# A change to a kernel

A Trainium2 kernel in Tile. Each change is traced through the code before it is run; then its result is given, and at the end why.

## The inputs

From the reference program:

~~~python
D_MODEL = 2048
BATCH = 1
SEQ = 1024
DEPTH = 1
DEC_BATCH = 8
DEC_SEQ = 8
PAST_LEN = 8192
PAGE_SIZE = 128
W_A = D_MODEL // 2
GROUP_A = 16
N_GROUPS_A = W_A // GROUP_A
P_STATE = 64
W_B = D_MODEL // 2
N_HEADS_B = 4
DK_B = W_B // 2 // N_HEADS_B
DV_B = W_B // N_HEADS_B
GATE_RANK = 16
GATE_TAU = 16.0
CHUNK = 16
EPS = 1e-6
IN_SPLITS = (W_A, W_A, N_HEADS_B * DK_B, N_HEADS_B * DK_B, W_B, W_B, GATE_RANK, D_MODEL, D_MODEL)
SPLIT_POINTS = tuple(int(s) for s in np.cumsum(IN_SPLITS)[:-1])
IN_COLS = int(sum(IN_SPLITS))
kernel_name = "hybrid_s5_gla_adaln_step"
_first_inputs = setup_inputs
_narrow_inputs = setup_inputs
~~~

The reference program's inputs, by name, type and shape:

~~~text
x_prompt: float32 [1, 1024, 2048]
x_sample: float32 [8, 8, 2048]
c_prompt: float32 [1, 2048]
c_sample: float32 [8, 2048]
state_ssm_re: float32 [1, 8, 64, 64]
state_ssm_im: float32 [1, 8, 64, 64]
state_gla: float32 [1, 8, 4, 128, 256]
w_ada: float32 [1, 2048, 6144]
b_ada: float32 [1, 6144]
norm_gain: float32 [1, 2048]
w_in: float32 [1, 2048, 9232]
lambda_re: float32 [1, 64, 64]
lambda_im: float32 [1, 64, 64]
log_dt: float32 [1, 64]
ssm_b_re: float32 [1, 64, 64, 16]
ssm_b_im: float32 [1, 64, 64, 16]
ssm_c_re: float32 [1, 64, 16, 64]
ssm_c_im: float32 [1, 64, 16, 64]
d_skip: float32 [1, 1024]
w_glu: float32 [1, 1024, 1024]
b_glu: float32 [1, 1024]
w_gate_up: float32 [1, 16, 512]
b_gate: float32 [1, 512]
gla_norm_gain: float32 [1, 1024]
w_a_out: float32 [1, 1024, 2048]
w_b_out: float32 [1, 1024, 2048]
w_out: float32 [1, 2048, 2048]
final_norm_gain: float32 [2048]
~~~

## The kernel

This version passes the check below. Parts that the changes do not touch are left out, as marked.

~~~python
import math
from contextlib import ExitStack
import numpy as np
import concourse.bass as bass
import concourse.tile as tile
from concourse import mybir
from concourse.masks import make_identity
F32 = mybir.dt.float32
F32R = mybir.dt.float32r
U8 = mybir.dt.uint8
AF = mybir.ActivationFunctionType
ALU = mybir.AluOpType
PSUM = bass.MemoryType.PSUM
DRAM = bass.MemoryType.DRAM
P = 128
D = 2048
KT = D // P
NSEQ = 8
TS = 64
TP = 1024
T = TS + TP
CH = [(0, 320), (320, 384), (704, 384)]
FCH = [(0, 416), (416, 416), (832, 256)]
EPS = 1e-6
QK4 = 512
class Hybrid:
    def __init__(self, ctx, tc, a):
        self.ctx, self.tc, self.nc, self.a = ctx, tc, tc.nc, a
        self.steps = self.gates = iter(())
        self.ticks = (7,)
        self.bgq = tc.nc.sync
    def pool(self, name, bufs=1, space=None, ctx=None):
        kw = {} if space is None else {"space": space}
        return (ctx or self.ctx).enter_context(self.tc.tile_pool(name=name, bufs=bufs, **kw))
    def wsplit(self, src, pool=None):
        nc = self.nc
        self.nraw = getattr(self, "nraw", 0) + 1
        if pool is None or self.nraw % 2:
            raw = self.wp.tile([P, QK4], F32, tag="wraw", name="wraw", bufs=2)
        else:
            raw = pool.tile([P, QK4], F32, tag="wraw", name="wraw3", bufs=2)
        nc.sync.dma_start(raw, src)
        hi = self.wp.tile([P, QK4], F32R, tag="whi", name="whi", bufs=6)
        nc.scalar.activation(hi, raw, AF.Copy)
        lo = self.wp.tile([P, QK4], F32R, tag="wlo", name="wlo", bufs=6)
        nc.vector.tensor_tensor(lo, raw, hi.bitcast(F32), ALU.subtract)
        return hi, lo
    def wload(self, w, j, nk):
        return [self.wsplit(w[j][:, q * QK4:(q + 1) * QK4]) for q in range(nk // 4)]
    def mm3(self, ps, wq, act, k, sl, start, stop):
        nc = self.nc
        hi, lo = wq[k // 4]
        c = slice((k % 4) * P, (k % 4 + 1) * P)
        ah, al = act[k]
        nc.tensor.matmul(ps, hi[:, c], ah[:, sl], start=start, stop=False)
        nc.tensor.matmul(ps, hi[:, c], al[:, sl], start=False, stop=False)
        nc.tensor.matmul(ps, lo[:, c], ah[:, sl], start=False, stop=stop)
    def product(self, w, js, act, evict, kouter=False):
        nk = len(act)
        if kouter:
            for _ in self.product_k(w, js, act, nk, evict):
                pass
            return
        for j in js:
            wq = self.wload(w, j, nk)
            for c, (t0, n) in enumerate(CH):
                ps = self.psum(True)
                for k in range(nk):
                    self.mm3(ps[:, :n], wq, act, k, slice(t0, t0 + n), k == 0, k == nk - 1)
                    if k in self.ticks:
                        next(self.steps, None)
                evict(j, c, t0, n, ps)
                next(self.steps, None)
                next(self.gates, None)
    def product_k(self, w, js, act, nk, evict):
        if len(js) == 2:
            banks = [self.psum(i < 3) for i in range(6)]
            parts = [[(banks[3 * i + c][:, :n], t0, n) for c, (t0, n) in enumerate(CH)] for i in range(2)]
            shared = []
        else:
            banks = [self.psum(i < 4) for i in range(7)]
            parts = [[(banks[0][:, :384], 0, 384), (banks[1][:, :384], 384, 384), (banks[2][:, :320], 768, 320)]]
            parts += [[(banks[2 * i + 3], 0, 512), (banks[2 * i + 4][:, :448], 512, 448), (banks[i][:, 384:], 960, 128)] for i in range(2)]
            shared = banks[:2]
        if shared:
            zf = self.wp.tile([P, QK4], F32, tag="wraw", name="zf", bufs=2)
            self.nc.vector.memset(zf, 0.0)
            z = self.wp.tile([P, QK4], F32R, tag="whi", name="z", bufs=6)
            self.nc.scalar.activation(z, zf, AF.Copy)
            for b in shared:
                self.nc.tensor.matmul(b, z[:, :P], z, start=True, stop=False)
        for k0 in range(0, nk, 2):
            q = k0 // 4
            if k0 % 4 == 0:
                wq = [{q: self.wsplit(w[j][:, q * QK4:(q + 1) * QK4])} for j in js]
            yield
            for k in range(k0, k0 + 2):
                for i in range(len(js)):
                    for c, (ps, t0, n) in enumerate(parts[i]):
                        joint = bool(shared) and (i == 0 and c < 2 or i > 0 and c == 2)
                        self.mm3(ps, wq[i], act, k, slice(t0, t0 + n), k == 0 and not joint, k == nk - 1 and not (joint and i == 0))
        for i, j in enumerate(js):
            for c, (ps, t0, n) in enumerate(parts[i]):
                evict(j, c, t0, n, ps)
    def psum(self, main):
        if main:
            return self.pmm.tile([P, 512], F32, tag="mm", name="mm")
        return self.pbg.tile([P, 512], F32, tag="bg", name="bg")
    def rsqrt(self, out, v, tmp):
        nc = self.nc
        nc.scalar.activation(tmp, v, AF.Sqrt, bias=self.eps)
        nc.vector.reciprocal(out, tmp)
        self.newton(out, v, tmp)
    def newton(self, out, v, tmp):
        nc = self.nc
        nc.vector.tensor_tensor(tmp, out, out, ALU.mult)
        nc.vector.scalar_tensor_tensor(tmp, v, EPS, tmp, ALU.add, ALU.mult)
        nc.vector.tensor_scalar(tmp, tmp, -0.5, 1.5, ALU.mult, ALU.add)
        nc.vector.tensor_tensor(out, out, tmp, ALU.mult)
    def setup(self):
        nc, a = self.nc, self.a
        self.cp = self.pool("const")
        self.wp = self.pool("weights")
        self.ap = self.pool("acts")
        self.ep = self.pool("evict")
        self.dp = self.pool("scratch", space=DRAM)
        self.pmm = self.pool("pmm", bufs=4, space=PSUM)
        self.pbg = self.pool("pbg", bufs=4, space=PSUM)
        cp = self.cp
        self.eps = cp.tile([P, 1], F32, name="eps")
        nc.vector.memset(self.eps, EPS)
        self.ident = cp.tile([P, P], F32, name="ident")
        make_identity(nc, self.ident)
        self.eye = cp.tile([P, 32], F32, name="eye")
        nc.vector.tensor_tensor(self.eye, self.ident[:, 0:32], self.ident[:, 32:64], ALU.add)
        nc.vector.tensor_tensor(self.eye, self.eye, self.ident[:, 64:96], ALU.add)
        nc.vector.tensor_tensor(self.eye, self.eye, self.ident[:, 96:128], ALU.add)
        self.ones_d = cp.tile([P, P], F32, name="ones_d")
        nc.vector.memset(self.ones_d, 1.0 / D)
    def act(self, dt, name):
        return self.ap.tile([P, T], dt, tag="act", name=name, bufs=32)
    def ada_inputs(self):
        nc, a, cp = self.nc, self.a, self.cp
        ctile = self.wp.tile([P, QK4], F32, tag="wraw", name="ctile", bufs=2)[:, :KT * 9]
        nc.sync.dma_start(ctile, a["cT"])
        cs = self.wp.tile([P, QK4], F32, tag="wraw", name="cs", bufs=2)[:, :KT * 9]
        nc.scalar.activation(cs, ctile, AF.Silu)
        cv = cs.rearrange("p (k r) -> p k r", r=9)
        self.c32 = cp.tile([P, KT, 32], F32, name="c32")
        nc.vector.memset(self.c32, 0.0)
        nc.vector.tensor_copy(self.c32[:, :, 0:9], cv)
        self.b_ada = cp.tile([P, 48], F32, name="b_ada")
        nc.sync.dma_start(self.b_ada, a["b_ada"])
        self.mod = cp.tile([P, 48, 9], F32, name="mod")
    def ada_chunk(self, j, ps):
        nc, a = self.nc, self.a
        for k in range(0, KT, 4):
            pair = j % 8
            r = 7 - k // 4 - j // 8 * 4
            if (r + 1) * self.RAWN[pair] // 8 == r * self.RAWN[pair] // 8:
                raw = self.act(F32, "adaraw")[:, :1024]
            else:
                raw = self.adap.tile([P, 1024], F32, tag="raw", name="adaraw2", bufs=7)
            nc.sync.dma_start(raw, a["w_ada"][j][:, k * 256:(k + 4) * 256])
            self.ada_mm(ps, k, raw, 4)
        self.ada_out(j, ps)
    def ada_mm(self, ps, k0, raw, n):
        for k in range(k0, k0 + n):
            i = 32 * (k % 4)
            self.nc.tensor.matmul(ps[i:i + 32, :256], self.c32[:, k, :], raw[:, (k - k0) * 256:(k - k0 + 1) * 256],
                                  start=k < 4, stop=k >= KT - 4, tile_position=(0, i))
    def ada_out(self, j, ps):
        nc = self.nc
        m = self.wp.tile([P, 512], F32, tag="wlo", name="m", bufs=6)[:, :256]
        nc.scalar.activation(m, ps[:, :256], AF.Copy)
        for i in range(2):
            nc.tensor.transpose(ps[:, i * P:(i + 1) * P], m[:, i * P:(i + 1) * P], self.ident)
        mod = self.mod[:, 2 * j:2 * j + 2, :]
        nc.vector.tensor_reduce(mod, ps[:, :256].rearrange("p (i g r) -> p i r g", i=2, g=4)[:, :, 0:9, :], mybir.AxisListType.X, ALU.add)
        nc.vector.tensor_tensor(mod, mod, self.b_ada[:, 2 * j:2 * j + 2].unsqueeze(2).broadcast_to([P, 2, 9]), ALU.add)
    def norm_in(self):
        nc, a = self.nc, self.a
        self.x = []
        ones_32 = self.adap.tile([P, P], F32, name="ones_32")
# ... lines 185 to 197 left out
        self.rs = self.rp.tile([P, T], F32, tag="rs", name="rs")
        tmp = self.act(F32, "rt")
        for c, (t0, n) in enumerate(CH):
            part = self.ep.tile([P, 416], F32, tag="ev", name="part", bufs=3)
# ... lines 202 to 205 left out
        nc.scalar.activation(self.rs, tmp, AF.Exp, scale=-0.5)
        for c, (t0, n) in enumerate(CH):
            self.newton(self.rs[:, t0:t0 + n], pss[c][:, :n], tmp[:, t0:t0 + n])
    def modulate(self, k):
# ... lines 210 to 212 left out
        A = ep.tile([P, 9], F32, tag="modA", name="modA", bufs=2)
        nc.vector.tensor_scalar(A, self.mod[:, 16 + k, :], 1.0, gain, ALU.add, ALU.mult)
        B = self.mod[:, k, 8:9]
# ... lines 216 to 223 left out
        hi, lo = self.act(F32R, "hh"), self.act(F32R, "hl")
# ... lines 225 to 229 left out
    NPAR = 37
    RAWN = (7, 0, 2, 3, 4, 4, 5, 6)
    def s5_setup(self):
        nc, a = self.nc, self.a
        V = nc.vector
        self.s5par = self.dp.tile([P, 64, self.NPAR], F32, name="s5par")
        self.kd = [self.dp.tile([P, 240], F32, name=f"kd{u}") for u in range(16)]
        self.sgn = self.cp.tile([P, 2], F32, name="sgn")
# ... lines 238 to 242 left out
        with ExitStack() as ctx:
            sp = self.pool("s5setup", ctx=ctx)
            n = [0]
            def new(m):
                n[0] += 1
                return sp.tile([P, m * 64], F32, tag=f"s{n[0]}", name=f"s{n[0]}")
# ... lines 249 to 252 left out
            zero = sp.tile([P, 112], F32, name="zero")
# ... lines 254 to 258 left out
            MAGIC = 1.5 * 2.0 ** 23
            e1, e2, e3 = new(2), new(2), new(2)
            ei = sp.tile([P, 128], mybir.dt.int32, name="ei")
# ... lines 262 to 326 left out
            par = sp.tile([P, 64, self.NPAR], F32, name="par")
# ... lines 328 to 364 left out
    def s5_load(self, u):
        nc, a, sp = self.nc, self.a, self.sp
        self.par = sp.tile([P, 4, self.NPAR], F32, tag="par", name="par", bufs=2)
        nc.gpsimd.dma_start(self.par, self.s5par[:, 4 * u:4 * u + 4, :])
        self.bc = sp.tile([P, 4, 4, 16], F32, tag="bc", name="bc")
        nc.gpsimd.dma_start(self.bc, a["s5bc"][u])
    def s5_tables_a(self, u):
        nc, a, sp = self.nc, self.a, self.sp
        V = nc.vector
        mul, add, sub = ALU.mult, ALU.add, ALU.subtract
        par, bc = self.par, self.bc
        bn, bs, cn, cs = (bc[:, i] for i in range(4))
        def col(i):
            return par[:, :, i:i + 1].broadcast_to([P, 4, 16])
        bb32 = sp.tile([P, 4, 32], F32, tag="bb", name="bb")
        V.memset(bb32[:, :, 16:32], 0.0)
        bb = bb32[:, :, 0:16]
        bw = sp.tile([P, 4, 16], F32, tag="bw", name="bw")
        bt = sp.tile([P, 576], F32, tag="w1", name="bt", bufs=2)[:, :64].rearrange("p (g h) -> p g h", h=16)
# ... lines 384 to 390 left out
        def outer(out, pr, pi, n, x, y, op):
            sh = [P, 4, n, 16]
            t = sp.tile([P, 576], F32, tag="w1", name="w1", bufs=2)[:, :64 * n].rearrange("p (g t h) -> p g t h", g=4, h=16)
            V.tensor_tensor(out, pr.unsqueeze(3).broadcast_to(sh), x.unsqueeze(2).broadcast_to(sh), mul)
            V.tensor_tensor(t, pi.unsqueeze(3).broadcast_to(sh), y.unsqueeze(2).broadcast_to(sh), mul)
            V.tensor_tensor(out, out, t, op)
        bm = sp.tile([P, 4, 8, 16], F32, tag="w1", name="bm", bufs=2)
        outer(bm, par[:, :, 0:8][:, :, ::-1], par[:, :, 9:17][:, :, ::-1], 8, bb, bw, add)
        ca = sp.tile([P, 4, 9, 16], F32, tag="ca", name="ca", bufs=2)
        outer(ca, par[:, :, 0:9], par[:, :, 9:18], 9, cn, cs, sub)
        return par, bb32, bm, ca
    def s5_tables_b(self, u, tables):
        nc, a, sp = self.nc, self.a, self.sp
        V = nc.vector
        mul, add, sub = ALU.mult, ALU.add, ALU.subtract
        par, bb32, bm, ca = tables
        ps = self.psum(False)
        for g in range(4):
            nc.tensor.transpose(ps[:, g * P:(g + 1) * P], bm[:, g].rearrange("p t h -> p (t h)"), self.ident)
        bmT = sp.tile([P, 4, P], F32, tag="bmT", name="bmT")
# ... lines 411 to 415 left out
        kk = sp.tile([P, P], F32, tag="w1", name="kk", bufs=2)
# ... lines 417 to 420 left out
        tm = sp.tile([P, 4, P], F32, tag="tm", name="tm")
        for s in range(8):
            nc.gpsimd.dma_start(tm[16 * s:16 * s + 16], kd[0:16, :, 16 * (7 - s):16 * (7 - s) + P])
        rot = sp.tile([P, 2, 4, P], F32, tag="rot", name="rot")
        V.memset(rot[:, 0, :, 0:1], 1.0)
        V.memset(rot[:, 1, :, 0:1], 0.0)
        for j in range(7):
            m = 1 << j
            t = sp.tile([P, 576], F32, tag="w1", name="rt", bufs=2)[:, :8 * m].rearrange("p (r g c) -> p r g c", r=2, g=4)
# ... lines 430 to 437 left out
    def s5_inputs(self, u):
        nc, a, sp = self.nc, self.a, self.sp
        U = sp.tile([P, 4, 136], F32, tag="U", name="U", bufs=2)
        for g in range(4):
            r = (u % 2) * 64 + 16 * g
            self.bgq.dma_start(U[:, g, :], self.uscr[u // 2][r:r + 16].rearrange("h s c -> s h c"))
        s0 = sp.tile([P, 2, 4, 8], F32, tag="s0", name="s0")
        self.bgq.dma_start(s0, a["s5s0"][u])
        return U, s0
    def s5_unit_a(self, u, tables, inputs):
        nc, a, sp = self.nc, self.a, self.sp
        V = nc.vector
        mul, add, sub = ALU.mult, ALU.add, ALU.subtract
        par, bmT, ca, tm, rot = tables
        U, s0 = inputs
        X = sp.tile([P, 4, 137], F32, tag="X", name="X")
# ... lines 454 to 460 left out
        fin = sp.tile([P, 4, 9], F32, tag="fin", name="fin")
        ft = sp.tile([P, 4, 8], F32, tag="ft", name="ft")
# ... lines 463 to 469 left out
        def swapped():
            xs = sp.tile([P, 4, 136], F32, tag="xs", name="xs")[:, :, 0:P]
            self.bgq.dma_start(xs[0:64], z[64:128])
            self.bgq.dma_start(xs[64:128], z[0:64])
            return xs
# ... lines 475 to 489 left out
    def s5_unit_b(self, u, tables, inputs, Z):
# ... lines 491 to 493 left out
        y = sp.tile([P, 4, 136], F32, tag="xs", name="y")
        for h in range(2):
            ps = self.psum(False)
            for g in range(2):
                o = ps[:, g * 136:(g + 1) * 136]
                G = 2 * h + g
# ... lines 500 to 503 left out
    def s5_run(self):
# ... lines 505 to 513 left out
        for u in range(16):
            if u < 15:
                self.s5_load(u + 1)
            Z = self.s5_unit_a(u, tabs, x)
# ... lines 518 to 529 left out
    def evict_u(self, j, c, t0, n, ps):
        nc = self.nc
        if c == 0:
            self.ut = self.rp.tile([P, 8, 136], F32, tag="rs", name="ut")
        nc.scalar.activation(self.ut[:, :, t0 // 8:(t0 + n) // 8], ps[:, :n].rearrange("p (c s) -> p s c", s=8), AF.Copy)
        if c == len(CH) - 1:
            nc.scalar.dma_start(self.uscr[j], self.ut)
    def glr(self, h):
        nc, a = self.nc, self.a
        wg = self.wp.tile([P, QK4], F32, tag="wraw", name="wg", bufs=2)
        nc.sync.dma_start(wg[:, :256], a["w_glr"])
        w2 = self.wp.tile([P, KT, 32], F32R, tag="whi", name="wg2", bufs=6)
# ... lines 542 to 544 left out
        self.ga = self.dp.tile([96, T], F32, name="ga")
        for t0, n in CH:
# ... lines 547 to 550 left out
            e = self.ep.tile([P, 416], F32R, tag="ev", name="ev", bufs=3)
# ... lines 552 to 556 left out
    def evict_to(self, dst, scale=1.0):
        nc = self.nc
        def ev(j, c, t0, n, ps):
            e = self.ep.tile([P, 416], F32, tag="ev", name="ev", bufs=3)
            nc.scalar.activation(e[:, :n], ps[:, :n], AF.Copy, scale=scale)
            nc.scalar.dma_start(dst[j][:, t0:t0 + n], e[:, :n])
        return ev
    def evict_silu(self, dst):
        nc = self.nc
        def ev(j, c, t0, n, ps):
            e = self.ep.tile([P, 416], F32, tag="ev", name="ev", bufs=3)
            nc.scalar.activation(e[:, :n], ps[:, :n], AF.Sigmoid)
            nc.vector.tensor_tensor(e[:, :n], e[:, :n], ps[:, :n], ALU.mult)
            nc.scalar.dma_start(dst[j][:, t0:t0 + n], e[:, :n])
        return ev
    def evict_v(self, j0):
        nc = self.nc
        def ev(j, c, t0, n, ps):
            hd, half = (j - j0) // 2, (j - j0) % 2
            e = self.ep.tile([P, 416], F32, tag="ev", name="ev", bufs=3)
            nc.scalar.activation(e[:, :n], ps[:, :n], AF.Copy)
            pt = self.psum(False)
            blocks = [(0, 64), (64, 128), (192, 128)] if t0 == 0 else [(i * P, P) for i in range(3)]
            for i, (b0, bn) in enumerate(blocks):
                nc.tensor.transpose(pt[:bn, i * P:(i + 1) * P], e[:, b0:b0 + bn], self.ident)
            o = self.ep.tile([P, 416], F32, tag="ev", name="evt", bufs=3)
            first = 1 if t0 == 0 else 0
            b = (t0 + 64) // P
            if first:
                pt2 = self.psum(False)
                er = self.ep.tile([P, 416], F32, tag="ev", name="er", bufs=3)
                nc.scalar.activation(er[:, :256].rearrange("p (b r t) -> p b r t", r=4, t=8),
                                     ps[:, :TS].rearrange("p (b t) -> p b t", t=8).unsqueeze(2).broadcast_to([P, 8, 4, 8]), AF.Copy)
                for i in range(2):
                    nc.tensor.transpose(pt2[:, i * P:(i + 1) * P], er[:, i * P:(i + 1) * P], self.ident)
                o2 = self.ep.tile([P, 416], F32, tag="ev", name="ev2", bufs=3)[:, :256]
                nc.scalar.activation(o2, pt2[:, :256], AF.Copy)
                nc.scalar.dma_start(self.vrep[hd][:, :, half * P:(half + 1) * P], o2.rearrange("p (a c) -> p a c", a=2))
                nc.scalar.activation(o[:64, 0:P], pt[:64, 0:P], AF.Copy)
                nc.scalar.dma_start(self.vscr[hd][0, :64, half * P:(half + 1) * P], o[:64, 0:P])
            nc.scalar.activation(o[:, first * P:384], pt[:, first * P:384], AF.Copy)
            nc.scalar.dma_start(
                self.vscr[hd][b + first:b + 3, :, half * P:(half + 1) * P].rearrange("b p c -> p b c"),
                o[:, first * P:384].rearrange("p (b c) -> p b c", c=P))
        return ev
    def gla_pool(self, ctx):
        nc, a = self.nc, self.a
        self.gp = gp = self.pool("gla", ctx=ctx)
        self.masks = gp.tile([P, 5, 16], U8, name="masks")
        t = gp.tile([P, 512], F32, tag="on", name="maskf", bufs=2)[:, :5 * 16].rearrange("p (m t) -> p m t", t=16)
        self.bgq.dma_start(t, a["masks"])
        nc.vector.tensor_copy(self.masks, t)
        self.ones_h = gp.tile([P, P], F32, name="ones_h")
        nc.vector.memset(self.ones_h, 1.0 / 256)
        self.one1 = gp.tile([P, 1], F32, name="one1")
        nc.vector.memset(self.one1, 1.0)
        self.bg = gp.tile([P, 4], F32, name="bg")
        self.bgq.dma_start(self.bg, a["b_gate"])
        self.parts = gp.tile([P, 4], F32, name="parts")
        self.bgq.dma_start(self.parts, a["parts"])
        self.wgu = gp.tile([96, 512], F32R, name="wgu")
        wg = gp.tile([P, 512], F32, tag="on", name="wgraw", bufs=2)[:96]
# ... lines 619 to 621 left out
        self.rst = gp.tile([P, 64], F32, name="rst")
        nc.vector.memset(self.rst, 1.0)
        nc.vector.memset(self.rst.rearrange("p (b t) -> p b t", t=8)[:, :, 0:1], 0.0)
    def gla_load(self, hd, t0, n):
        nc, a, gp = self.nc, self.a, self.gp
        def new(tag, shape):
            return gp.tile(shape, F32, tag=tag, name=tag, bufs=2)
# ... lines 629 to 634 left out
        if n == 64:
            nc.vector.memset(qt[:, TS:TS + 32], 0.0)
            vi = self.gs.tile([64, 256], F32, tag="vi", name="vi")
# ... lines 638 to 645 left out
    def gla_run(self):
        units = [(hd, 0, 64) for hd in range(4)] + [(hd, 64 + 256 * i, 256) for i in range(4) for hd in range(4)]
        unit = lambda i: self.gla_unit(*units[i], self.nxt, units[i + 1] if i + 1 < len(units) else None)
        V = self.nc.vector
        with ExitStack() as ctx:
            self.gs = self.pool("samples", ctx=ctx)
            self.sc = self.gs.tile([64, 1, 64], F32, name="scs")
# ... lines 653 to 658 left out
        with ExitStack() as ctx:
            pp = self.pool("prompt", ctx=ctx)
            self.S = [pp.tile([P, 256], F32, name=f"St{h}") for h in range(4)]
            self.sc = pp.tile([P, 2, P], F32, name="scp")
# ... lines 663 to 666 left out
    def gla_unit(self, hd, t0, n, inputs, following):
        nc, a, gp = self.nc, self.a, self.gp
        V = nc.vector
        mul, add, sub = ALU.mult, ALU.add, ALU.subtract
# ... lines 671 to 677 left out
        def new(tag, w=256, bufs=1):
            return gp.tile([P, w], F32, tag=tag, name=tag, bufs=bufs)
        pg = self.psum(False)
        gr = gp.tile([96, 256], F32R, tag="gr", name="gr")[:, :n]
        nc.scalar.activation(gr, gt, AF.Copy)
        nc.tensor.matmul(pg[:, :n], self.wgu[:, hd * P:(hd + 1) * P], gr, start=True, stop=True)
        bias = self.bg[:, hd:hd + 1]
        t1, b = new("t1")[:, :n], new("b")[:, :n]
        nc.scalar.activation(t1, pg[:, :n], AF.Abs, bias=bias)
        nc.scalar.activation(t1, t1, AF.Exp, scale=-1.0)
        nc.scalar.activation(t1, t1, AF.Ln, bias=self.one1)
# ... lines 689 to 698 left out
        blk = lambda x, w: x.rearrange("p (b t) -> p b t", t=w)
        G = rows // 32
        sc = self.sc
        scd = new("scd", 64)[:rows, :ncs * 32].rearrange("p (c t) -> p c t", c=ncs)
        ps = self.psum(False)
# ... lines 704 to 714 left out
        def decays(m):
            w = 2 * m
            d, g = new("d", bufs=2)[:, :n], new("g", bufs=2)[:, :n]
            V.tensor_tensor(blk(d, w), blk(b, w), blk(b, w)[:, :, m - 1:m].broadcast_to([P, n // w, w]), sub)
            nc.scalar.activation(blk(d, w)[:, :, 0:m], blk(d, w)[:, :, 0:m], AF.Exp, scale=-sc16)
            nc.scalar.activation(blk(d, w)[:, :, m:w], blk(d, w)[:, :, m:w], AF.Exp, scale=sc16)
            V.tensor_tensor(blk(g, w)[:, :, 0:m], blk(d, w)[:, :, 0:m], blk(k, w)[:, :, 0:m], mul)
            V.tensor_tensor(blk(g, w)[:, :, m:w], blk(d, w)[:, :, m:w], blk(q, w)[:, :, m:w], mul)
            return g
# ... lines 724 to 743 left out
        last = ()
# ... lines 745 to 754 left out
        nc.scalar.activation(eb, b, AF.Exp, scale=sc16)
        V.tensor_tensor(blk(kd, cl), blk(b, cl), blk(b, cl)[:, :, cl - 1:cl].broadcast_to([P, n // cl, cl]), sub)
        nc.scalar.activation(kd, kd, AF.Exp, scale=-sc16)
# ... lines 758 to 772 left out
        kT = gp.tile([P, 256], F32R if samp else F32, tag="kT", name="kT")
        nc.scalar.activation(kT, pt[:, :256], AF.Copy)
        if samp:
# ... lines 776 to 778 left out
            vr = self.gs.tile([P, 2, 256], F32R, tag="vr", name="vr")
# ... lines 780 to 823 left out
        else:
# ... lines 825 to 827 left out
            S = self.S[hd]
# ... lines 829 to 846 left out
        pm = self.psum(False)
        nc.tensor.matmul(pm[:, :n], self.ones_h, osq[:, :n], start=True, stop=True)
        rs, rt = new("rsn")[:, :n], new("t1")[:, :n]
# ... lines 850 to 853 left out
    def ada_gates(self):
        nc, a = self.nc, self.a
        for j in range(16, 24):
            ps = self.psum(False)
            for k in range(0, KT, 8):
                raw = self.gp2.tile([P, 2048], F32, tag="raw", name="gateraw", bufs=3)
                nc.sync.dma_start(raw, a["w_ada"][j][:, k * 256:(k + 8) * 256])
                yield
                self.ada_mm(ps, k, raw, 8)
            yield
            self.ada_out(j, ps)
    def split_act(self, x, on_act=False, engine=None):
        nc = self.nc
        hi, lo = self.act(F32R, "ahi"), self.act(F32R, "alo")
        if on_act:
            nc.scalar.activation(hi, x, AF.Copy)
        else:
            nc.vector.tensor_copy(hi, x)
        (engine or nc.vector).tensor_tensor(lo, x, hi.bitcast(F32), ALU.subtract)
        return hi, lo
    def stage(self, name):
        return self.p2.tile([P, T], F32, tag="st", name=name, bufs=7)
    def gelu_y(self, i):
        nc = self.nc
        y = self.stage("yt")
        yv = y.rearrange("p (s c) -> p s c", s=8)
        for uu in range(2):
            for g in range(4):
                r = uu * 64 + g * 16
                nc.gpsimd.dma_start(yv[r:r + 16], self.yscr[2 * i + uu][:, g, :].rearrange("(t h) c -> h t c", h=16))
        g = self.stage("g")
        nc.scalar.activation(g.rearrange("p (c s) -> p c s", s=8), y.rearrange("p (s c) -> p c s", s=8), AF.Gelu_apprx_tanh)
        return self.split_act(g)
    def branch_a(self):
        nc, a = self.nc, self.a
        V = nc.vector
        g = [self.gelu_y(i) for i in range(8)]
        acts = []
        st = {}
        def ev(j, c, t0, n, ps):
            if c == 0:
                st["x"], st["z"] = self.stage("ax"), self.stage("az")
                nc.gpsimd.dma_start(st["z"], self.zas[j])
                V.tensor_tensor(st["x"], g[j][0].bitcast(F32), g[j][1].bitcast(F32), ALU.add)
                st["s"] = self.stage("as")
            s = st["s"][:, t0:t0 + n]
            nc.scalar.activation(s, ps[:, :n], AF.Sigmoid, bias=self.b_glu[:, j:j + 1])
            if c == len(CH) - 1:
                V.tensor_tensor(st["x"], st["x"], st["s"], ALU.mult)
                V.tensor_tensor(st["x"], st["x"], st["z"], ALU.mult)
                acts.append(self.split_act(st["x"]))
# ... lines 905 to 907 left out
    def branch_b(self, i):
        nc = self.nc
        x, z = self.stage("bx"), self.stage("bz")
        nc.gpsimd.dma_start(x, self.oscr[i // 2][:, i % 2, :])
        nc.gpsimd.dma_start(z, self.zbs[i])
        nc.vector.scalar_tensor_tensor(x, x, self.hgain[:, i:i + 1], z, ALU.mult, ALU.mult)
        return self.split_act(x, True)
    def merge(self, aa):
        nc, a = self.nc, self.a
        V = nc.vector
        M = {}
        def gated(m, keep):
            st = {}
            def ev(j, c, t0, n, ps):
                if c == 0:
                    st["m"] = self.stage("m")
                    nc.gpsimd.dma_start(st["m"], m[j])
                    nc.scalar.activation(st["m"], st["m"], AF.Sigmoid)
                mm = st["m"][:, t0:t0 + n]
                V.tensor_tensor(mm, mm, ps[:, :n], ALU.mult)
                if keep:
                    M[j] = st["m"]
                elif c == len(CH) - 1:
                    V.tensor_tensor(mm := st["m"], mm, M.pop(j), ALU.add)
                    nc.gpsimd.dma_start(self.mscr[j], mm)
            return ev
        ea, eb = gated(self.mas, True), gated(self.mbs, False)
        self.product(a["w_a_out"], range(0, 3), aa, ea)
        bb = [self.branch_b(i) for i in range(8)]
# ... lines 937 to 940 left out
    def final(self):
        nc, a = self.nc, self.a
        V = nc.vector
        mul, add = ALU.mult, ALU.add
        mg = []
        ev_tile = lambda name: self.ep.tile([P, 416], F32, tag="ev", name=name, bufs=3)
        for t0, n in FCH:
            sl = slice(t0, t0 + n)
            first, last = t0 == 0, t0 == FCH[-1][0]
            ys = []
            acc = None
            def ev(j, ps):
                nonlocal acc
                x = ev_tile("xr")[:, :n]
                nc.gpsimd.dma_start(x, a["xT"][j][:, sl])
                if j % 2 == 0:
                    ys.append(p3.tile([P, 2, 416], F32, tag="y", name="y", bufs=8)[:, :, :n])
                y = ys[-1][:, j % 2, :]
                p0 = 0
                if first:
                    p0 = TS
                    yv = y[:, :TS].rearrange("p (b t) -> p b t", t=8)
                    V.tensor_tensor(yv, ps[:, :TS].rearrange("p (b t) -> p b t", t=8),
                                    self.mod[:, 32 + j, 0:8].unsqueeze(2).broadcast_to([P, 8, 8]), mul)
                    V.tensor_tensor(y[:, :TS], y[:, :TS], x[:, :TS], add)
                V.scalar_tensor_tensor(y[:, p0:], ps[:, p0:n], self.mod[:, 32 + j, 8:9], x[:, p0:], mul, add)
                if j == 0:
                    acc = p3.tile([P, 416], F32, tag="acc", name="acc")[:, :n]
                    nc.scalar.activation(acc, y, AF.Square)
                else:
                    nc.scalar.activation(x, y, AF.Square)
                    V.tensor_tensor(acc, acc, x, add)
                nc.scalar.activation(y, y, AF.Copy, scale=self.fgain[:, j:j + 1])
            groups = [range(0, 6), range(6, 9)] if first else []
            groups += [[j] for j in range(9 if first else 0, 16)]
            for js in groups:
                start = first and js[0] == 0
                ps = [self.psum(i < 3) for i in range(len(js))]
                for q in range(KT // 4):
                    if start:
                        for k in range(4 * q, 4 * q + 4):
                            x = self.stage("mx")
                            nc.gpsimd.dma_start(x, self.mscr[k])
                            mg.append(self.split_act(x, True, nc.gpsimd if k % 3 == 1 else None))
                    wq = {j: self.wsplit(a["w_out"][j][:, q * QK4:(q + 1) * QK4], pool=None if start else p3) for j in js}
                    for k in range(4 * q, 4 * q + 4):
                        for i, j in enumerate(js):
                            self.mm3(ps[i][:, :n], {q: wq[j]}, mg, k, sl, k == 0, k == KT - 1)
                if start:
                    self.p2ctx.close()
                    p3 = self.pool("p3")
                for i, j in enumerate(js):
                    ev(j, ps[i])
            pm = self.psum(False)
            if last:
                m = n // P
                for i in range(m):
                    nc.tensor.matmul(pm[:, i:i + 1], acc[:, i * P:(i + 1) * P], self.ones_d[:, 0:1], start=True, stop=True)
                r = ev_tile("rs3")[:, :m]
                self.rsqrt(r, pm[:, :m], ev_tile("rt3")[:, :m])
                rs = self.psum(False)[:, :n]
                for i in range(m):
                    nc.tensor.matmul(rs[:, i * P:(i + 1) * P], r[:, i:i + 1].broadcast_to([P, P]), self.ident, start=True, stop=True)
                rc = ev_tile("rc3")[:, :n]
                nc.scalar.activation(rc, rs, AF.Copy)
            else:
                nc.tensor.matmul(pm[:, :n], self.ones_d, acc, start=True, stop=True)
                rs = rc = ev_tile("rs3")[:, :n]
                self.rsqrt(rs, pm[:, :n], ev_tile("rt3")[:, :n])
            for i in range(8):
                e, r = (nc.gpsimd, rc) if (i % 3 == 2 if last else i not in (0, 2)) else (V, rs)
                e.tensor_tensor(ys[i], ys[i], r.unsqueeze(1).broadcast_to([P, 2, n]), mul)
                (nc.sync if last or i % 2 == 0 else nc.gpsimd).dma_start(a["o_y"][2 * i:2 * i + 2, :, sl].rearrange("j p t -> p j t"), ys[i])
    def run(self):
        nc, a = self.nc, self.a
        dram = lambda shape, n: self.dp.tile(shape, F32, name=n)
        self.setup()
        for n, name, w in (("gain", "norm_gain", KT), ("fgain", "final_norm_gain", KT), ("hgain", "gla_norm_gain", 8), ("b_glu", "b_glu", 8)):
            setattr(self, n, self.cp.tile([P, w], F32, name=n))
            nc.sync.dma_start(getattr(self, n), a[name])
        self.dsk = self.cp.tile([P, 16], F32, name="dsk")
        nc.sync.dma_start(self.dsk, a["d_skip"])
        self.uscr = [dram([P, 8, 136], f"u{i}") for i in range(8)]
        self.yscr = [dram([P, 4, 136], f"y{i}") for i in range(16)]
        for n, m in (("zas", 8), ("zbs", 8), ("mas", 16), ("mbs", 16), ("mscr", 16), ("qscr", 4), ("kscr", 4)):
            setattr(self, n, [dram([P, T], f"{n}{i}") for i in range(m)])
        self.vscr = [dram([9, P, 256], f"v{i}") for i in range(4)]
# ... lines 1028 to 1030 left out
        rp = ExitStack()
        self.rp = self.pool("rs", ctx=rp)
        adap = ExitStack()
        self.adap = self.pool("ada", ctx=adap)
        self.norm_in()
        h = []
        w = a["w_in"]
        first = self.product_k(w, [0, 1, 2], h, KT, self.evict_u)
        ps = self.psum(False)
        next(first)
        for j in range(10):
            if j < 8:
                self.ada_chunk(j, ps or self.psum(False))
                self.ada_chunk(8 + j, self.psum(False))
                ps = None
# ... lines 1046 to 1049 left out
        for _ in first:
# ... lines 1051 to 1060 left out
        for _ in self.steps:
# ... lines 1062 to 1071 left out
        for _ in self.steps:
# ... lines 1073 to 1078 left out
        ev = self.evict_silu(rows(32, self.zbs))
        self.product(w, range(32, 38), h, ev)
        self.product(w, [38, 39], h, ev, kouter=True)
        for _ in self.gates:
            pass
        gates.close()
        self.p2ctx = ExitStack()
# ... lines 1086 to 1089 left out
def prep(i):
# ... lines 1091 to 1103 left out
    tiles = lambda w: w.reshape(w.shape[0] // P, P, w.shape[1] // P, P).transpose(2, 1, 0, 3).reshape(w.shape[1] // P, P, -1)
    g["w_in"] = tiles(wi72)
    hl = lambda re, im: np.concatenate([re, im], 0)
    lam = [np.tile(f[n][0].T, (2, 1)) for n in ("lambda_re", "lambda_im")]
    lam.append(np.tile(f["log_dt"][0][None], (P, 1)))
# ... lines 1109 to 1125 left out
    lo = np.stack([t % 32 // 8 == 2, t % 32 // 8 == 1], 1)
# ... lines 1127 to 1131 left out
OUTS = {"o_y": (KT, P, T), "o_s5": (16, P, 4, 9), "o_gla_p": (4, P, 256), "o_gla_s": (4, P, 8, 256)}
def finish(r):
    y = r["o_y"].reshape(D, T).T
    s5 = r["o_s5"].reshape(16, 2, 64, 4, 9).transpose(1, 4, 0, 3, 2).reshape(2, 9, 64, 64)
    c = np.ascontiguousarray
    return (c(y[TS:].reshape(1, TP, D)), c(y[:TS].reshape(8, 8, D)),
            c(s5[0, 8].reshape(1, 1, 64, 64)), c(s5[1, 8].reshape(1, 1, 64, 64)),
            c(r["o_gla_p"].reshape(1, 1, 4, P, 256)),
            c(s5[0, :8].reshape(1, 8, 64, 64)), c(s5[1, :8].reshape(1, 8, 64, 64)),
            c(r["o_gla_s"].transpose(2, 0, 1, 3).reshape(1, 8, 4, P, 256)))
def kernel(**inputs):
# ... lines 1143 to 1146 left out
    for name, v in prep(inputs).items():
        arrays[f"in_{name}_dram"] = v
        a[name] = nc.dram_tensor(f"in_{name}_dram", v.shape, mybir.dt.from_np(v.dtype), kind="ExternalInput").ap()
    for i, (name, shape) in enumerate(OUTS.items()):
        a[name] = nc.dram_tensor(f"out_{i}_dram", shape, F32, kind="ExternalOutput").ap()
# ... lines 1152 to 1157 left out
~~~

## The check

Each version is built for the chip and then run in the instruction-level simulator with its race detector on. The run must end, and the outputs must be finite and agree with the reference within bounds. A version can fail by a data race, a semaphore race, a deadlock, NaN or inf, wrong values, a read of memory that it has not written, or a refusal by the build. The simulator fills memory that was never written with NaN and refuses most reads of bytes that still belong to an earlier tile. Tile gives a tile its slot at its first write; tiles of one tag take their slots in the order in which the code first writes them, while other ready work may be reordered; a deadlock over slots is found when the kernel is built.

## Change 1, to the kernel above

~~~diff
--- before.py
+++ after.py
@@ -20,7 +20,8 @@
 TP = 1024
 T = TS + TP
 CH = [(0, 320), (320, 384), (704, 384)]
-FCH = [(0, 416), (416, 416), (832, 256)]
+SH = 384
+FT = T - 2 * SH
 EPS = 1e-6
 QK4 = 512
 class Hybrid:
@@ -38,7 +39,7 @@
         if pool is None or self.nraw % 2:
             raw = self.wp.tile([P, QK4], F32, tag="wraw", name="wraw", bufs=2)
         else:
-            raw = pool.tile([P, QK4], F32, tag="wraw", name="wraw3", bufs=2)
+            raw = pool.tile([P, QK4], F32, tag="wraw", name="wraw3", bufs=8)
         nc.sync.dma_start(raw, src)
         hi = self.wp.tile([P, QK4], F32R, tag="whi", name="whi", bufs=6)
         nc.scalar.activation(hi, raw, AF.Copy)
@@ -108,7 +109,7 @@
         return self.pbg.tile([P, 512], F32, tag="bg", name="bg")
     def rsqrt(self, out, v, tmp):
         nc = self.nc
-        nc.scalar.activation(tmp, v, AF.Sqrt, bias=self.eps)
+        nc.scalar.activation(tmp, v, AF.Sqrt, bias=self.eps[:v.shape[0]])
         nc.vector.reciprocal(out, tmp)
         self.newton(out, v, tmp)
     def newton(self, out, v, tmp):
@@ -938,79 +939,200 @@
         for j in range(3, 16):
             self.product(a["w_a_out"], [j], aa, ea)
             self.product(a["w_b_out"], [j], bb, eb)
+    SWEEPS = (("a11", "11"), ("a12", "21"), ("s1", "t1"), ("s2", "t2"), ("s3", "t3"), ("a22", "t4"), ("s4", "22"))
+    def left(self, w, an, pair, q, scr, raws):
+        nc = self.nc
+        j1, j2 = pair
+        def load(src):
+            raw = raws()
+            nc.sync.dma_start(raw, src)
+            return raw
+        blk = lambda j, k: load(w[j][:, (2 * k + q) * QK4:(2 * k + q + 1) * QK4])
+        def both(x, y, op):
+            nc.gpsimd.tensor_tensor(x, x, y, op)
+            return x
+        if an == "a11":
+            x = blk(j1, 0)
+        elif an == "a12":
+            x = blk(j1, 1)
+        elif an == "a22":
+            x = blk(j2, 1)
+        elif an == "s1":
+            x = both(blk(j2, 0), blk(j2, 1), ALU.add)
+            nc.gpsimd.dma_start(scr[0][:, q, :], x)
+        elif an == "s2":
+            x = both(load(scr[0][:, q, :]), blk(j1, 0), ALU.subtract)
+            nc.gpsimd.dma_start(scr[1][:, q, :], x)
+        elif an == "s3":
+            x = both(blk(j1, 0), blk(j2, 0), ALU.subtract)
+        else:
+            x = both(blk(j1, 1), load(scr[1][:, q, :]), ALU.subtract)
+        hi = self.wp.tile([P, QK4], F32R, tag="whi", name="whi", bufs=6)
+        nc.scalar.activation(hi, x, AF.Copy)
+        lo = self.wp.tile([P, QK4], F32R, tag="wlo", name="wlo", bufs=6)
+        nc.vector.tensor_tensor(lo, x, hi.bitcast(F32), ALU.subtract)
+        return hi, lo
+    def right(self, b, k, o, new):
+        nc = self.nc
+        sub = lambda out, x, y: nc.gpsimd.tensor_tensor(out, x, y, ALU.subtract)
+        def ld(i, h):
+            x = new()
+            nc.gpsimd.dma_start(x, self.mscr[8 * i + k][:, h * SH:(h + 1) * SH])
+            return x
+        if b in ("11", "21", "22"):
+            x = ld(int(b[0]) - 1, int(b[1]) - 1)
+        elif b == "t3":
+            x = ld(1, 1)
+            sub(x, x, ld(0, 1))
+        else:
+            x = ld(0, 1)
+            sub(x, x, ld(0, 0))
+            if b != "t1":
+                sub(x, ld(1, 1), x)
+            if b == "t4":
+                sub(x, x, ld(1, 0))
+        self.split_beside(o, x, SH)
+    def split_beside(self, o, x, n):
+        self.nc.scalar.activation(o[:, :n], x, AF.Copy)
+        self.nc.vector.tensor_tensor(o[:, n:2 * n], x, o[:, :n].bitcast(F32), ALU.subtract)
     def final(self):
         nc, a = self.nc, self.a
         V = nc.vector
-        mul, add = ALU.mult, ALU.add
-        mg = []
+        mul, add, sub = ALU.mult, ALU.add, ALU.subtract
         ev_tile = lambda name: self.ep.tile([P, 416], F32, tag="ev", name=name, bufs=3)
-        for t0, n in FCH:
-            sl = slice(t0, t0 + n)
-            first, last = t0 == 0, t0 == FCH[-1][0]
-            ys = []
-            acc = None
-            def ev(j, ps):
-                nonlocal acc
-                x = ev_tile("xr")[:, :n]
-                nc.gpsimd.dma_start(x, a["xT"][j][:, sl])
-                if j % 2 == 0:
-                    ys.append(p3.tile([P, 2, 416], F32, tag="y", name="y", bufs=8)[:, :, :n])
-                y = ys[-1][:, j % 2, :]
-                p0 = 0
-                if first:
-                    p0 = TS
-                    yv = y[:, :TS].rearrange("p (b t) -> p b t", t=8)
-                    V.tensor_tensor(yv, ps[:, :TS].rearrange("p (b t) -> p b t", t=8),
-                                    self.mod[:, 32 + j, 0:8].unsqueeze(2).broadcast_to([P, 8, 8]), mul)
-                    V.tensor_tensor(y[:, :TS], y[:, :TS], x[:, :TS], add)
-                V.scalar_tensor_tensor(y[:, p0:], ps[:, p0:n], self.mod[:, 32 + j, 8:9], x[:, p0:], mul, add)
+        w = a["w_out"]
+        ops = [self.act(F32R, "op") for _ in range(16)]
+        Y = [self.act(F32, "y") for _ in range(16)]
+        sets = [ops[:8], ops[8:]]
+        pairs = [(j, j + 1) for j in range(0, 16, 2)]
+        sscr = [[self.dp.tile([P, 2, QK4], F32, name=f"ws{p}_{i}") for i in range(2)] for p in range(8)]
+        acc = [None, None]
+        def residual(j, t0, n, c, out=None):
+            x = ev_tile("xr")[:, :n]
+            nc.gpsimd.dma_start(x, a["xT"][j][:, t0:t0 + n])
+            p0 = 0
+            if t0 == 0:
+                p0 = TS
+                cv = c[:, :TS].rearrange("p (b t) -> p b t", t=8)
+                V.tensor_tensor(cv, cv, self.mod[:, 32 + j, 0:8].unsqueeze(2).broadcast_to([P, 8, 8]), mul)
+                V.tensor_tensor(c[:, :TS], c[:, :TS], x[:, :TS], add)
+            y = c if out is None else out
+            V.scalar_tensor_tensor(y[:, p0:], c[:, p0:], self.mod[:, 32 + j, 8:9], x[:, p0:], mul, add)
+            return y, x
+        def fin(j, h, c):
+            y, x = residual(j, h * SH, SH, c)
+            if acc[h] is None:
+                acc[h] = p3.tile([P, SH], F32, tag=f"acc{h}", name="acc")
+                nc.scalar.activation(acc[h], y, AF.Square)
+            else:
+                nc.scalar.activation(x, y, AF.Square)
+                nc.gpsimd.tensor_tensor(acc[h], acc[h], x, add)
+            nc.scalar.activation(y, y, AF.Copy, scale=self.fgain[:, j:j + 1])
+        p3 = None
+        wraw = lambda: self.wp.tile([P, QK4], F32, tag="wraw", name="wraw", bufs=2)
+        def raws():
+            self.nraw += 1
+            if p3 is None or self.nraw % 5 == 0:
+                return wraw()
+            return p3.tile([P, QK4], F32, tag="wraw", name="wraw3", bufs=8)
+        opx = lambda: self.stage("mx")[:, :SH] if p3 is None else p3.tile([P, SH], F32, tag="opx", name="opx", bufs=4)
+        for k in range(8):
+            self.right("11", k, sets[0][k], opx)
+        for r, (an, bn) in enumerate(self.SWEEPS):
+            B = sets[r % 2]
+            for i, pair in enumerate(pairs):
+                ps = self.psum(True)[:, :SH]
+                for q in range(2):
+                    hi, lo = self.left(w, an, pair, q, sscr[i], raws)
+                    for k in range(4):
+                        c = slice(k * P, (k + 1) * P)
+                        bh, bl = B[4 * q + k][:, :SH], B[4 * q + k][:, SH:2 * SH]
+                        nc.tensor.matmul(ps, hi[:, c], bh, start=q + k == 0, stop=False)
+                        nc.tensor.matmul(ps, hi[:, c], bl, start=False, stop=False)
+                        nc.tensor.matmul(ps, lo[:, c], bh, start=False, stop=q + k == 4 and k == 3)
+                if r < 6:
+                    self.right(self.SWEEPS[r + 1][1], i, sets[(r + 1) % 2][i], opx)
+                    if r == 0 and i == 7:
+                        self.p2ctx.close()
+                        p3 = self.pool("p3")
+                else:
+                    x = opx()[:, :FT]
+                    nc.gpsimd.dma_start(x, self.mscr[i][:, 2 * SH:])
+                    self.split_beside(sets[1][i], x, FT)
+                y1, y2 = Y[pair[0]], Y[pair[1]]
+                c11, y, x, c22 = y1[:, :SH], y1[:, SH:2 * SH], y2[:, :SH], y2[:, SH:2 * SH]
+                if r == 0:
+                    nc.scalar.activation(x, ps, AF.Copy)
+                elif r == 1:
+                    V.tensor_tensor(c11, x, ps, add)
+                    fin(pair[0], 0, c11)
+                elif r == 2:
+                    V.tensor_tensor(y, x, ps, add)
+                elif r == 3:
+                    V.tensor_tensor(x, x, ps, add)
+                    V.tensor_tensor(y, y, ps, add)
+                elif r == 4:
+                    V.tensor_tensor(x, x, ps, add)
+                    V.tensor_tensor(c22, y, ps, add)
+                    fin(pair[1], 1, c22)
+                elif r == 5:
+                    V.tensor_tensor(x, x, ps, sub)
+                    fin(pair[1], 0, x)
+                else:
+                    V.tensor_tensor(y, y, ps, add)
+                    fin(pair[0], 1, y)
+        n, t0 = FT, 2 * SH
+        mg = [(o[:, :n], o[:, n:2 * n]) for o in sets[1] + sets[0]]
+        facc = p3.tile([P, n], F32, tag="facc", name="facc")
+        for j0 in [0] + list(range(4, 16)):
+            js = range(0, 4) if j0 == 0 else [j0]
+            ps = [self.psum(True) for j in js]
+            for q in range(4):
+                if j0 == 0 and q == 2:
+                    for k in range(8):
+                        x = opx()[:, :n]
+                        nc.gpsimd.dma_start(x, self.mscr[8 + k][:, t0:])
+                        self.split_beside(sets[0][k], x, n)
+                wq = {j: self.wsplit(w[j][:, q * QK4:(q + 1) * QK4], pool=p3) for j in js}
+                for k in range(4 * q, 4 * q + 4):
+                    for i, j in enumerate(js):
+                        self.mm3(ps[i][:, :n], {q: wq[j]}, mg, k, slice(0, n), k == 0, k == KT - 1)
+            for i, j in enumerate(js):
+                y, x = residual(j, t0, n, ps[i][:, :n], Y[j][:, t0:])
                 if j == 0:
-                    acc = p3.tile([P, 416], F32, tag="acc", name="acc")[:, :n]
-                    nc.scalar.activation(acc, y, AF.Square)
+                    nc.scalar.activation(facc, y, AF.Square)
                 else:
                     nc.scalar.activation(x, y, AF.Square)
-                    V.tensor_tensor(acc, acc, x, add)
+                    V.tensor_tensor(facc, facc, x, add)
                 nc.scalar.activation(y, y, AF.Copy, scale=self.fgain[:, j:j + 1])
-            groups = [range(0, 6), range(6, 9)] if first else []
-            groups += [[j] for j in range(9 if first else 0, 16)]
-            for js in groups:
-                start = first and js[0] == 0
-                ps = [self.psum(i < 3) for i in range(len(js))]
-                for q in range(KT // 4):
-                    if start:
-                        for k in range(4 * q, 4 * q + 4):
-                            x = self.stage("mx")
-                            nc.gpsimd.dma_start(x, self.mscr[k])
-                            mg.append(self.split_act(x, True, nc.gpsimd if k % 3 == 1 else None))
-                    wq = {j: self.wsplit(a["w_out"][j][:, q * QK4:(q + 1) * QK4], pool=None if start else p3) for j in js}
-                    for k in range(4 * q, 4 * q + 4):
-                        for i, j in enumerate(js):
-                            self.mm3(ps[i][:, :n], {q: wq[j]}, mg, k, sl, k == 0, k == KT - 1)
-                if start:
-                    self.p2ctx.close()
-                    p3 = self.pool("p3")
-                for i, j in enumerate(js):
-                    ev(j, ps[i])
-            pm = self.psum(False)
-            if last:
-                m = n // P
-                for i in range(m):
-                    nc.tensor.matmul(pm[:, i:i + 1], acc[:, i * P:(i + 1) * P], self.ones_d[:, 0:1], start=True, stop=True)
-                r = ev_tile("rs3")[:, :m]
-                self.rsqrt(r, pm[:, :m], ev_tile("rt3")[:, :m])
-                rs = self.psum(False)[:, :n]
-                for i in range(m):
-                    nc.tensor.matmul(rs[:, i * P:(i + 1) * P], r[:, i:i + 1].broadcast_to([P, P]), self.ident, start=True, stop=True)
-                rc = ev_tile("rc3")[:, :n]
-                nc.scalar.activation(rc, rs, AF.Copy)
+            if j0 == 0:
+                rs = p3.tile([P, 2 * SH], F32, tag="rs", name="rs")
+                for h in range(2):
+                    pm = self.psum(False)[:, :SH]
+                    nc.tensor.matmul(pm, self.ones_d, acc[h], start=True, stop=True)
+                    self.rsqrt(rs[:, h * SH:(h + 1) * SH], pm, ev_tile("rt3")[:, :SH])
             else:
-                nc.tensor.matmul(pm[:, :n], self.ones_d, acc, start=True, stop=True)
-                rs = rc = ev_tile("rs3")[:, :n]
-                self.rsqrt(rs, pm[:, :n], ev_tile("rt3")[:, :n])
-            for i in range(8):
-                e, r = (nc.gpsimd, rc) if (i % 3 == 2 if last else i not in (0, 2)) else (V, rs)
-                e.tensor_tensor(ys[i], ys[i], r.unsqueeze(1).broadcast_to([P, 2, n]), mul)
-                (nc.sync if last or i % 2 == 0 else nc.gpsimd).dma_start(a["o_y"][2 * i:2 * i + 2, :, sl].rearrange("j p t -> p j t"), ys[i])
+                for j in [j0 - 4] if j0 < 12 else [2 * j0 - 16, 2 * j0 - 15]:
+                    e = nc.gpsimd if j % 3 else V
+                    e.tensor_tensor(Y[j][:, :t0], Y[j][:, :t0], rs, mul)
+                    nc.gpsimd.dma_start(a["o_y"][j][:, :t0], Y[j][:, :t0])
+        pm = self.psum(False)
+        tiles = [(0, P), (P, P), (2 * P, n - 2 * P)]
+        for i, (o, m) in enumerate(tiles):
+            nc.tensor.matmul(pm[:m, i:i + 1], facc[:, o:o + m], self.ones_d[:, 0:1], start=True, stop=True)
+        r = ev_tile("rs3")
+        V.memset(r[:, :3], 1.0)
+        for c, m in ((slice(0, 2), P), (slice(2, 3), n - 2 * P)):
+            self.rsqrt(r[:m, c], pm[:m, c], ev_tile("rt3")[:m, c])
+        rs = self.psum(False)[:, :n]
+        for i, (o, m) in enumerate(tiles):
+            nc.tensor.matmul(rs[:, o:o + m], r[:m, i:i + 1].broadcast_to([m, P]), self.ident[:m, :m], start=True, stop=True)
+        rc = ev_tile("rc3")[:, :n]
+        nc.scalar.activation(rc, rs, AF.Copy)
+        for j in range(16):
+            e, r = (nc.gpsimd, rc) if j % 3 == 2 else (V, rs)
+            e.tensor_tensor(Y[j][:, t0:], Y[j][:, t0:], r, mul)
+            nc.sync.dma_start(a["o_y"][j][:, t0:], Y[j][:, t0:])
     def run(self):
         nc, a = self.nc, self.a
         dram = lambda shape, n: self.dp.tile(shape, F32, name=n)
~~~

### Trace

1. The hunks in order.
- Constants: `FCH` goes; `SH = 384` and `FT = 1088 - 768 = 320` arrive.
- `wsplit`: the tag `wraw` of the passed pool gets 8 buffers instead of 2.
- `rsqrt`: the bias becomes `self.eps[:v.shape[0]]`.
- New `SWEEPS`, `left`, `right`, `split_beside`: weight combinations, activation combinations and hi/lo pairs side by side in one `act` tile.
- `final`: rewritten. It uses 16 `op` and 16 `y` tiles of tag `act`, 16 DRAM scratch tiles, `pmm` and `pbg` banks, tag `ev`, and a `p3` pool holding `wraw`, `opx`, `acc0`, `acc1`, `facc`, `rs`.

2. Algebra of the seven products. Let A11, A12 be the K halves of row tile j1, and A21, A22 those of j2. `ld(i, h)` gives B with K half i and token half h. Then s1 = A21+A22, s2 = s1-A11, s3 = A11-A21 and s4 = A12-s2. For the right side, t1 = B12-B11, t2 = B22-t1 (`sub(x, ld(1, 1), x)`), t3 = B22-B12 and t4 = t2-B21.
The evictions run as follows:
- r=0: x = P1.
- r=1: c11 = P1 + A12·B21.
- r=2: y = P1 + s1t1.
- r=3: x += s2t2 and y += s2t2.
- r=4: c22 = y + s3t3 and x += s3t3.
- r=5: x -= A22·t4.
- r=6: y += s4·B22.

These are the Winograd forms: C22 = P1+s2t2+s1t1+s3t3, C21 = P1+s2t2+s3t3-A22t4, C12 = P1+s2t2+s1t1+s4B22. Each sign matches. At r=4 the update of `x` comes before the `c22` line, but `c22` reads only `y` and `ps`.

3. Block indices. `blk(j, k)` reads columns `(2*k+q)*512`, which are K tiles 8k+4q to 8k+4q+3. `B[4*q + k]` holds `mscr[8*i + k]`, so q=1, k=3 uses tile 7 of the half. `start=q + k == 0` is true only at q=k=0. `stop=q + k == 4 and k == 3` is true only at q=1, k=3. One group has 24 matmuls in one bank of 384 fp32, under the 512 limit.

4. Are B tiles overwritten while in use? In sweep r, `B = sets[r % 2]`, and `right` writes `sets[(r + 1) % 2][i]`, last read in sweep r-1. Those are the same tiles, so Tile orders the write after those reads. At r=5, `right("22")` fills set 0. At r=6 set 0 is read while set 1 takes the tail tokens of `mscr[0..7]`. Set 0 gets `mscr[8..15]` at `j0 == 0 and q == 2`, traced before the matmuls of k=8, and `mg = sets[1] + sets[0]` agrees. No stale operand arises.

5. Slots of `act`: 32 buffers. The branch activations, 8 hi/lo pairs for a and 8 for b, account for 32 during merge. First writes in `final` go: set 0 (8), then set 1 and odd Y tiles interleaved in r=0 (16), then even Y tiles in r=1 (8). That makes 32, and no `act` tile is requested afterwards. The slots become free through merge products, none of which waits on `final`. No cycle.

6. Could the small rings lock? In r=0 `p3 is None`, so each `left` takes one `wraw` of two. From r=1 on every fifth goes to `wp`, the rest to `p3`'s eight. `both` holds at most two, and the second is freed by the GpSimd operation. `t4` requests four `opx`, of which at most two must be live together. In the tail, js = 0..3 needs 4 hi and 4 lo of 6; the third hi of the next q waits for matmuls of the earlier q, which need nothing newer. Four `ps` fill the four `pmm` banks, and their evictions use only `ev`, Y and `facc`. At the end `r` and two `rt3` fill the three `ev` slots, and `rc3` waits on a tile whose readers are already issued. The rings advance in program order.

7. Closing p2. At r=0, i=7, `right` runs before `self.p2ctx.close()`, so the last `stage` use precedes it. `p3` is set next, and the closures read the rebound variable. `fin` first runs at r=1, so `p3.tile` exists. `p3` needs 8·2048 + 4·1536 + 2·1536 + 1280 + 3072 = 29952 bytes per partition. The former one needed 8·3328 + 1664 + 2·2048 = 32384, so space shrinks.

8. Scratch in DRAM. s1 writes `scr[0][:, q, :]` in r=2 from the GpSimd queue; s2 reads it in r=3 from the sync queue and writes `scr[1]`; s4 reads that in r=6. The Trainium skill says queues do not order such DMAs and a completion wait is needed. These are tiles of pool `scratch`, so Tile records the read after write and emits that wait. Names `ws{p}_{i}` are distinct, as `kd{u}` are.

9. `residual`. For h=0, columns 0..63 are scaled by per-sequence factors in place and x added; `y[:, 64:]` takes the prompt factor `mod[:, 32+j, 8:9]`. For h=1 and the tail, p0=0 covers everything. In the tail `c` is PSUM, `out` is `Y[j][:, 768:]`, width 320, and only one PSUM input is used. Each half's `acc` sees 16 squares: half 0 from r=1 and r=5, half 1 from r=4 and r=6. `facc` sees 16. `acc`, `rs`, `rc` and Y are SBUF where GpSimd touches them, so the ban on PSUM for GpSimd holds.

10. Output coverage. j0 = 4..11 stores j = 0..7 and j0 = 12..15 stores 8,9 to 14,15, all for columns 0..767. `rs` is computed at j0=0 from complete sums. The last loop stores columns 768..1087 for all j.

11. Final normalisation. Tiles are (0,128), (128,128), (256,64). The third matmul writes `pm[:64, 2:3]`. Each group is one matmul, so clearing the bank's bits by a later `start` loses no data. Is unwritten PSUM read? `rsqrt` reads `pm[:128, 0:2]` and `pm[:64, 2:3]` only, and the bias slice has 64 rows there. The broadcast matmul uses `r[:64, 2:3]` with `ident[:64, :64]`, K=64, output 128×64, giving r[b] in every row. All read bytes are written.

12. Operands. `o[:, :n].bitcast(F32)` on a slice matches the dtype width, and both halves are written as F32R by ScalarE and VectorE, as the matmul operands require. Left-out lines of `run`, `merge` and `branch_a` concern pool opening and earlier phases; no printed remaining line names `FCH`.

13. Accuracy. The split happens after the fp32 combination, so products keep hi·hi, hi·lo and lo·hi. Winograd sums enlarge rounding by a small factor only; the exact bound is not printed.

14. Nothing found fails. The riskiest new access is in-place reuse of `sets` across sweeps beside the moved p2 closing; `sets[(r + 1) % 2][i]` and the `right` call before `close()` settle both. The forecast is that the version passes, with residual doubt over builder limits and tolerance.

Verdict before the run: it passes the check (chance of passing: 84 in 100).

### Result

The version passed the check. It also gave the right result on a Trainium2 chip.

## Why change 1 passed

A near version read memory that it had not written, or went out of bounds:

~~~text
RuntimeError: Attempt to read data for sbuf tensor y_25025 (id: 2790) accessed memory that's potentially conflicting with
  - alo_22250 (line 142, 
~~~

From that version to this one:

~~~diff
--- before.py
+++ after.py
@@ -1008,5 +1008,5 @@
         sscr = [[self.dp.tile([P, 2, QK4], F32, name=f"ws{p}_{i}") for i in range(2)] for p in range(8)]
         acc = [None, None]
-        def residual(j, t0, n, c, ps, out=None):
+        def residual(j, t0, n, c, out=None):
             x = ev_tile("xr")[:, :n]
             nc.gpsimd.dma_start(x, a["xT"][j][:, t0:t0 + n])
@@ -1021,5 +1021,5 @@
             return y, x
         def fin(j, h, c):
-            y, x = residual(j, h * SH, SH, c, None)
+            y, x = residual(j, h * SH, SH, c)
             if acc[h] is None:
                 acc[h] = p3.tile([P, SH], F32, tag=f"acc{h}", name="acc")
~~~

The easiest break is the tail columns of the `Y` tiles. The tail call is the first to write them, `residual(j, t0, n, ps[i][:, :n], Y[j][:, t0:])`: the fourth argument is the PSUM source, the fifth the destination. With the signature `def residual(j, t0, n, c, out=None)` the fifth binds to `out`, so `y = c if out is None else out` picks the SBUF slice. There `t0` is 768, `p0` is 0, and the `scalar_tensor_tensor` fills all 320 columns.

The near version had `def residual(j, t0, n, c, ps, out=None)`. The diff leaves the tail call alone, so its fifth argument became the unused `ps`, `out` stayed `None`, and the result stayed in PSUM. Sweeps write only columns 0 to 767, so the last loop's `e.tensor_tensor(Y[j][:, t0:], Y[j][:, t0:], r, mul)` read bytes that no write to that tile had covered. The message fits: a read of an SBUF tensor `y` conflicts with `alo`, an earlier split tile, and `alo` and `y` share tag `act`. The reading instruction is likely this one; the message does not print it. The deciding rule is Python's positional binding in the code, plus the check's refusal of reads of an earlier tile's bytes.

The trace in hindsight. The forecast was right. Step 9 decided it: "`c` is PSUM, `out` is `Y[j][:, 768:]`, width 320", the write whose absence broke the near version. Step 10 named the columns 768 to 1087 that are read back. Step 14 called reuse of `sets` and the p2 closing the riskiest access; the near run points to the `Y` tail instead, which step 9 had closed. The recounts hold: 32 `act` first writes, 29952 against 32384 bytes, 16 squares per accumulator. Step 5 rests partly on left-out lines of `branch_a` and `merge`, step 12 on those of `run`. The pass settles the doubts over builder limits and tolerance; the chip run gave the right result too.

To carry over. When a helper gains an optional destination argument, bind every positional call against its signature and confirm that each column range of a reused-slot tile is written before its later in-place read.
